# A change to a kernel

A Trainium2 kernel in raw Bass. Each change is traced through the code before it is run; then its result is given, and at the end why.

## The inputs

From the reference program:

~~~python
D_MODEL = 1024
BATCH = 1
SEQ = 256
DEPTH = 2
CTX_LEN = 256
GRID_W = 64
EPS = 1e-6
SSM_WIDTH = 512
SSM_GROUP = 16
SSM_GROUPS = SSM_WIDTH // SSM_GROUP
SSM_STATE = 64
DT_MIN = 0.001
DT_MAX = 0.1
RET_WIDTH = 512
RET_HEADS = 4
RET_HEAD_DIM = RET_WIDTH // RET_HEADS
RET_CHUNK = 128
ROPE_BASE = 10000.0
PEER_HEADS = 8
PEER_NKEYS = 128
PEER_EXPERTS = PEER_NKEYS * PEER_NKEYS
PEER_DKEY = 128
PEER_TOPK = 16
PEER_BLOCK = 128
IN_COLS = SSM_WIDTH + 4 * RET_WIDTH + 2 * D_MODEL
IN_SPLITS = (SSM_WIDTH, SSM_WIDTH + RET_WIDTH, SSM_WIDTH + 2 * RET_WIDTH,
             SSM_WIDTH + 3 * RET_WIDTH, SSM_WIDTH + 4 * RET_WIDTH,
             SSM_WIDTH + 4 * RET_WIDTH + D_MODEL)
kernel_name = "hybrid_s5_retention_peer_diffusion_trunk"
~~~

The reference program's inputs, by name, type and shape:

~~~text
x: float32 [1, 256, 1024]
c: float32 [1, 1024]
ctx: float32 [1, 256, 1024]
c_ctx: float32 [1024]
w_mod: float32 [2, 1024, 6144]
b_mod: float32 [2, 6144]
norm1_g: float32 [2, 1024]
norm2_g: float32 [2, 1024]
w_in: float32 [2, 1024, 4608]
ssm_B_re: float32 [2, 32, 64, 16]
ssm_B_im: float32 [2, 32, 64, 16]
ssm_C_re: float32 [2, 32, 16, 64]
ssm_C_im: float32 [2, 32, 16, 64]
ssm_D: float32 [2, 512]
ssm_lam_re_f: float32 [2, 32, 64]
ssm_lam_im_f: float32 [2, 32, 64]
ssm_log_dt_f: float32 [2, 32]
ssm_lam_re_b: float32 [2, 32, 64]
ssm_lam_im_b: float32 [2, 32, 64]
ssm_log_dt_b: float32 [2, 32]
w_ssm_glu: float32 [2, 512, 2048]
ret_decay_f: float32 [2, 4]
ret_decay_b: float32 [2, 4]
w_ret_up: float32 [2, 512, 1024]
w_out: float32 [2, 1024, 1024]
peer_w_q: float32 [2, 1024, 1024]
peer_sub_keys: float32 [2, 8, 2, 128, 64]
peer_u: float32 [2, 16384, 1024]
peer_v: float32 [2, 16384, 1024]
final_norm_g: float32 [1024]
~~~

## The kernel

This version passes the check below. Parts that the changes do not touch are left out, as marked.

~~~python
import math
from contextlib import ExitStack
import concourse.bass as bass
import numpy as np
from concourse import mybir
P = 128
DM = 1024
KD = DM // P
CTX, SEQ = 256, 256
TL = CTX + SEQ
DEPTH = 2
SSM = 512
# ... lines 13 to 15 left out
GRID_W = 64
EPS = 1e-6
NH, NK, TOPK = 8, 128, 16
# ... lines 19 to 21 left out
RING = 4
SLOT = 2048
MOD_UNITS = 24
FRONT_UNITS = 6
DIST_UNIT = 1
S5_ITER = 4
# ... lines 28 to 51 left out
S_LR, S_RHO, S_RHI, S_RLO, S_BR, S_BI = range(6)
# ... lines 53 to 55 left out
STAGES = [("mod", 0, 0)]
for _l in range(DEPTH):
    STAGES += [("norm1", _l, 0), ("front", _l, 0), ("s5", _l, 0), ("ret", _l, 0), ("merge", _l, 0)]
# ... lines 59 to 62 left out
def next_mod(stage):
    return {("route", 0, 1): 0, ("route", 0, 0): 1}.get(stage)
EARLY, LATE = 2 * MOD_UNITS // 6, 3 * MOD_UNITS // 6
# ... lines 66 to 71 stand in the diff
    return LAST if stage == ("route", 0, 1) else 0
def dense_tokens(l):
    return 384 if l < DEPTH - 1 else 192
# ... lines 75 to 77 left out
    return sum(gathers(m) for m in range(l))
def mean_bank(st):
    return 0 if passes_done(st) and st[0] != "norm2" else 7
# ... lines 81 to 87 stand in the diff
    for st in STAGES:
        out[st] = base
        base += units_of(st)
    return out
BASE = first_units()
# ... lines 93 to 117 left out
class Chain:
    def __init__(self, eng, sem):
        self.eng, self.sem, self.n, self.extra = eng, sem, 0, None
    def value(self):
        return self.n if self.extra is None else self.extra + self.n
    def link(self, ins):
        self.mark(ins)
        self.eng.wait_ge(self.sem, self.value())
# ... lines 126 to 133 left out
def build_program(nc, a, until=None):
    stages = STAGES if until is None else STAGES[:until]
    ctx = ExitStack()
    with ctx:
        def sb(name, shape, dt=F32, on=ctx):
            return on.enter_context(nc.sbuf_tensor(name, shape, dt))
        def sem(name):
            return ctx.enter_context(nc.semaphore(name))
        lend = ExitStack()
        xT = sb("xT", [P, KD, TL], on=lend)
        lend.close()
        lend = ExitStack()
        hLo0 = sb("hLo0", [P, KD, TL], F32R, on=lend)
        lend.close()
        lend = ExitStack()
# ... lines 149 to 157 left out
        lend = ExitStack()
        ring = sb("ring", [P, RING, SLOT], on=lend)
# ... lines 160 to 163 left out
        lend = ExitStack()
# ... lines 165 to 168 left out
        lend = ExitStack()
        hT = sb("hT", [P, KD, TL], on=lend)
        lend.close()
        lend = ExitStack()
# ... lines 173 to 175 left out
        lend = ExitStack()
# ... lines 177 to 181 left out
        lend = ExitStack()
        pj = sb("pj", [P, 24, TL], on=lend)
        lend.close()
        lend = ExitStack()
# ... lines 186 to 188 left out
        lend = ExitStack()
# ... lines 190 to 192 left out
        lend = ExitStack()
# ... lines 194 to 215 left out
        gk = sb("gk", [P, 2, 8, 9 * 16], on=sub)
        lend = ExitStack()
        hs1 = sb("hs1", [P, KD, TL], on=lend)
        lend.close()
        lend = ExitStack()
        hLo1 = sb("hLo1", [P, KD, TL], F32R, on=lend)
        lend.close()
        wk = sb("wk", [P, 2, 8, P], on=sub)
        kbar = sb("kbar", [P, 2, 240], on=sub)
        mk = sb("mk", [P, 8, P], on=sub)
        late = ExitStack()
        mrowL = sb("mrowL", [P, 3 * DM], on=late)
        late.close()
        u2 = sb("u2", [P, 2, 8, NC], on=sub)
        gst = sb("gst", [P, 2, 8, NC], on=sub)
        hx = sb("hx", [P, 2, 8, NC], on=sub)
        wA = sb("wA", [P, SLOT], F32R, on=sub)
        unat = pj[:, 20:24, :].rearrange("p a b -> p (a b)").rearrange("p (g r c) -> p g r c", r=4, c=16)
        ynat = gst[:, 1, :, :].rearrange("p g c -> p (g c)").rearrange("p (t c) -> p t c", t=T8)
        pmag = tab[:, :, :, :].rearrange("p a g c -> p (a g c)")[:, 0:NG * 17].rearrange("p (a b) -> p a b", b=17)
        sub.close()
        sub = ExitStack()
# ... lines 238 to 244 left out
        sub.close()
        sub = ExitStack()
# ... lines 247 to 323 left out
        ps = ctx.enter_context(nc.psum_tensor("ps", [P, 8, 512], F32))
# ... lines 325 to 329 left out
        x_held = sem("x_held")
        x_low_back, x_half_back, x_back = sem("x_low_back"), sem("x_half_back"), sem("x_back")
        stored = sem("stored")
        used = [sem(f"used{s}") for s in range(RING)]
        dve_own, act_own = sem("dve_own"), sem("act_own")
        cond_zero, cond_ready, mod_row, mod_col, mod_done = sem("cond_zero"), sem("cond_ready"), sem("mod_row"), sem("mod_col"), sem("mod_done")
        mod_out = sem("mod_out")
# ... lines 337 to 342 stand in the diff
        yn_ps, yn_ready, yt_ps = sem("yn_ps"), sem("yn_ready"), sem("yt_ps")
        sq_ready, mean_ready, std_ready, h_ready = sem("sq_ready"), sem("mean_ready"), sem("std_ready"), sem("h_ready")
        h_scaled = sem("h_scaled")
        proj_out = sem("proj_out")
# ... lines 347 to 378 left out
        hL = pj[:, 0:KD, 0:CTX]
        iota = cst[:, C_IOTA:C_IOTA + P]
# ... lines 381 to 388 stand in the diff
        def unit_used(eng, u, i=None, per=0):
            n = u // RING + 1
            eng.wait_ge(used[u % RING], n if i is None else i * (per // RING) + n)
        def slot(u, k, n):
            return ring[:, u % RING, 0:k * n].rearrange("p (k n) -> p k n", n=n)
        CREDIT = {s.name: n for s, n in ((mod_row, 4), (gate_ready, 4), (gate_ps, 4), (w_ready, 2))}
        def count(eng, s, n):
            eng.wait_ge(s, n + CREDIT[s.name])
        def scaled(l, k, s):
            return (hs1 if l else xT)[:, k, s]
# ... lines 399 to 416 left out
        def gather_arrived(eng, l, n, i):
            per = 8 * gathers(l) // (NK // RING)
            eng.wait_ge(gather_in[n % 2], i * per + 16 * ((gathers_before(l) + n) // 2 + 1))
        block = ctx.enter_context(nc.Block())
        @block.sync
        def _(sp):
            sp.dma_start(cst[:, :], a["consts"]).then_inc(const_in, 16)
            sp.dma_start(par[:, :], a["params"]).then_inc(const_in, 16)
            sp.dma_start(xT[:, :, :], a["x_t"]).then_inc(const_in, 16)
            def load(u, src, i=None, per=0):
                n = u // RING
                if i is None:
                    if n >= 1:
                        sp.wait_ge(used[u % RING], n)
                else:
                    sp.wait_ge(used[u % RING], i * (per // RING) + n)
                w = src.shape[-1]
                sp.dma_start(ring[:, u % RING, 0:w], src).then_inc(unit_in[u % RING], 16)
# ... lines 435 to 442 left out
            def load_in(l, k, i=None):
                e, n = BASE[("experts", l, 0)] + k, units_before(("experts", l, 0)) + k - RING
                if i is not None:
                    sp.wait_ge(a_ready, i * RING + (n + 1))
                    src = a["experts"][l, bass.ds(i * RING + k, 1)].rearrange("o p n -> (o p) n")
                else:
                    if k >= RING:
                        sp.wait_ge(a_ready, n + 1)
                    else:
                        sp.wait_ge(used[e % RING], e // RING)
                    src = a["experts"][l, k]
                sp.dma_start(ring[:, e % RING, 0:DM], src[:, 0:DM]).then_inc(u_in[e % RING], 16)
            def load_out(l, k, i=None):
                e = BASE[("experts", l, 0)] + k
                sp.wait_ge(used[e % RING], e // RING if i is None else i + e // RING)
                src = a["experts"][l, k] if i is None else a["experts"][l, bass.ds(i * RING + k, 1)].rearrange("o p n -> (o p) n")
                sp.dma_start(ring[:, e % RING, DM:2 * DM], src[:, DM:2 * DM]).then_inc(unit_in[e % RING], 16)
# ... lines 460 to 474 left out
            for st in stages:
                kind, l, h = st
                u = BASE[st]
                if kind == "mod":
                    stream(u, a["w_mod"][0, 0:EARLY], EARLY)
                elif kind == "front":
                    for k in range(FRONT_UNITS):
                        load(u + front_at(l, k), a["w_front"][l, k])
                        if l == 0:
                            for m in (2 * k, 2 * k + 1):
# ... lines 485 to 490 stand in the diff
                        sp.wait_ge(k_copied, n + 1)
                        scratch = a["k_scratch"][n]
                        sp.dma_start(scratch, kbar[:, :, :]).then_inc(k_out, 16)
                        sp.wait_ge(k_out, 16 * (n + 1))
                        for b in range(T8):
# ... lines 496 to 507 stand in the diff
                            load(u + 4 * i + 4, a["s5_bc"][l, i + 1])
                        taps(i)
                        load(u + 4 * i + 3, a["w_side"][l, 3 * i + 2])
                elif kind == "ret":
                    load(u, a["dist"])
# ... lines 513 to 515 left out
                elif kind == "route":
                    stream(u, a["w_q"][l], WQ_UNITS)
                    if h == 1:
                        sp.wait_ge(h_ready, KD * (norms_before(("norm2", l, h)) + 1))
                        sp.dma_start(keys[:, :, :], a["keys"][l]).then_inc(keys_in, 16)
# ... lines 521 to 533 left out
                elif kind == "experts" and l < DEPTH - 1:
                    back = a["gate_scratch"].rearrange("m p n t -> p m n t")
                    load_in(l, RING)
                    for b in range(NEAR // BACK):
                        experts_turns(l, RING + BACK * b, BACK // RING)
                        s_ = slice(BACK * b, BACK * (b + 1))
                        for parity in range(2):
                            sp.wait_ge(spill_out[parity], 8 * spills_before(st))
                        count(sp, w_ready, units_before(st) + BACK * (b + 1))
                        sp.dma_start(gateA[:, :, s_, :], back[:, :, s_, :]).then_inc(gate_back, 16)
# ... lines 544 to 550 left out
                elif kind == "final":
                    sp.wait_ge(fin_ready, KD)
                    sp.dma_start(a["out"], fout[:, :, :]).then_inc(stored, 16)
                    sp.wait_ge(stored, 16)
        @block.gpsimd
        def _(pool):
            def gather(l, k):
                at = NK - gathers(l) + k
                pool.indirect_dma_start(gbuf[:, k % 2, :], None, a[f"expert_rows{l}"],
                                        bass.IndirectOffsetOnAxis(gidx[:, at:at + 1], 0)).then_inc(gather_in[k % 2], 16)
            for st in stages:
                kind, l, h = st
                if kind == "route":
                    p = passes_before(st)
                    if h:
                        pool.wait_ge(h_ready, KD * (norms_before(("norm2", l, h)) + 1))
                        for k in range(TOPK):
                            last = pool.memset(nth[:, k, :], float(k))
# ... lines 569 to 575 stand in the diff
                    pool.wait_ge(gidx_ready, l + 1)
                    if l == DEPTH - 1:
                        for t_ in (gidx, gval):
# ... lines 579 to 583 left out
                    pool.wait_ge(x_held, 16 * (l + 1))
# ... lines 585 to 589 left out
                elif kind == "experts":
# ... lines 591 to 596 left out
                    pool.dma_start(xT[:, lo_, :], a["x_scratch"][:, lo_, :]).then_inc(x_low_back, 16)
                    pool.wait_ge(y_ready, l + 1)
                    pool.dma_start(xT[:, up_, mine], a["x_scratch"][:, up_, mine]).then_inc(x_half_back, 16)
                    pool.dma_start(xT[:, up_, other], a["x_scratch"][:, up_, other]).then_inc(x_back, 16)
                elif kind == "front" and l:
                    pool.wait_ge(nat_low, l + 1)
                    pool.wait_ge(proj_out, 18 * l + 3)
                    pool.tensor_tensor(hL, hHi[:, :, CTX:TL].bitcast(F32), hLo1[:, :, CTX:TL].bitcast(F32),
                                       ALU.add).then_inc(h_rebuilt, 1)
                elif kind == "ret" and l == 0:
                    pool.wait_ge(proj_out, 18)
                    pool.dma_start(xT[:, :, :], a["x_t"]).then_inc(x_again, 16)
        @block.tensor
        def _(pe):
            pe.wait_ge(const_in, 48)
            def mm(out, w, x, start, stop, **k):
                return pe.matmul(out, w, x, start=start, stop=stop, **k)
# ... lines 614 to 619 left out
            def mod_row_of(v, n, bank, cond, i=0):
# ... lines 621 to 627 left out
                last.then_inc(used[v % RING], 1)
# ... lines 629 to 632 left out
            def mod_columns(l, s0, s1, row, bank, begin=0):
                count(pe, mod_row, l * MOD_UNITS + MOD_UNITS // 6 * s1)
                for c in range(s0 * KD, s1 * KD):
                    at = (c - begin * KD) * P
                    last = mm(ps[:, bank, 2 * c:2 * c + 2], row[:, at:at + P], cst[:, C_SEL:C_SEL + 2], True, True)
                last.then_inc(mod_col, 1)
            for st in stages:
# ... lines 640 to 653 left out
                elif kind == "front":
                    for k in range(FRONT_UNITS):
                        f = u + front_at(l, k)
                        arrived(pe, f)
                        if k >= 2:
                            pe.wait_ge(proj_out, 18 * l + k - 1)
                        b = 2 * (k % 2)
                        high, low = front_high_at(k), elo[:, f % RING, :]
                        pe.wait_ge(fwh_ready, FRONT_UNITS * l + k + 1)
                        if k < 4:
# ... lines 664 to 672 left out
                            if k == 0:
                                for part in range(3):
                                    if part == 1:
                                        pe.wait_ge(fwl_ready, FRONT_UNITS * l + 1)
# ... lines 677 to 683 left out
                            else:
                                pe.wait_ge(fwl_ready, FRONT_UNITS * l + k + 1)
# ... lines 686 to 692 left out
                        else:
                            pe.wait_ge(fwl_ready, FRONT_UNITS * l + k + 1)
# ... lines 695 to 700 left out
                        last.then_inc(used[f % RING], 1)
                        if l == 0:
                            if k == 1:
                                pe.wait_ge(proj_out, 1)
# ... lines 705 to 708 left out
                elif kind == "s5":
                    lo, hi = layer_width(l)
                    w_ = hi - lo
                    pe.wait_ge(proj_out, 18 * l + FRONT_UNITS)
# ... lines 713 to 721 left out
                    def weights(i, c):
                        n = 4 * l + i
                        pe.wait_ge(q_ready, n + 1)
                        if c == 0:
                            pe.wait_ge(s_taken, n)
                        pe.wait_ge(w_copied, 2 * n + c)
                        for g in range(8):
# ... lines 729 to 735 stand in the diff
                        for g2 in range(2):
                            for pos, at, w, kern in ((0, 16, 112, B_BRE), (7, 128, 16, B_RE), (8, 0, 112, B_FRE)):
# ... lines 738 to 753 stand in the diff
                        pe.wait_ge(u2_copied, n + 1)
                        for c in range(2):
                            for g in range(8):
                                for d in range(2):
                                    last = mm(ps[HALF * d:HALF * d + HALF, 4 + c, NC * g:NC * g + NC],
# ... lines 759 to 772 stand in the diff
                        n = 4 * l + i
                        pe.wait_ge(yn_ready, n + 1)
                        if i + 1 < S5_ITER:
# ... lines 776 to 778 left out
                        for t in range(T8):
                            for h_ in range(2):
                                last = mm(ps[HALF * h_:HALF * h_ + HALF, 7, NC * t:NC * t + NC], ynat[:, t, :],
# ... lines 782 to 788 stand in the diff
                        w = slot(v, 2 * KD, P)
                        if l:
# ... lines 791 to 793 left out
                        for j in range(2):
                            for c in range(KD):
                                if l:
                                    last = mm(ps[:, b + j, 0:w_], w[:, j * KD + c, :], hL[:, c, :],
                                              c == 0, c == KD - 1)
                                else:
                                    high, low = side_high_at(3 * i + k), elo[:, v % RING, :]
                                    s_ = slice((j * KD + c) * P, (j * KD + c + 1) * P)
# ... lines 802 to 804 left out
                        last.then_inc(used[v % RING], 1)
                    def rotated():
                        pe.wait_ge(s_taken, 4 * (l + 1))
                        pe.wait_ge(proj_out, 18 * l + FRONT_UNITS + 2)
                        for j, src in enumerate((qT, kT)):
                            if j:
                                pe.wait_ge(ys_ready, 4 * (l + 1))
                            for hd in range(RH):
                                last = mm(ps[:, 4 + 2 * j + hd // 2, (hd % 2) * 256:(hd % 2) * 256 + 256],
# ... lines 814 to 820 stand in the diff
                    weights(0, 1)
                    for i in range(S5_ITER):
                        ahead = i + 1 < S5_ITER
# ... lines 824 to 828 left out
                        if ahead:
                            chunks(i + 1)
# ... lines 831 to 847 stand in the diff
                elif kind == "ret":
                    lo = layer_width(l)[0]
                    pe.wait_ge(proj_out, 18 * (l + 1) - 1)
                    pe.wait_ge(roped, 2 * (l + 1))
                    pe.wait_ge(ys_ready, 4 * (l + 1))
                    def outs(hd):
# ... lines 854 to 857 left out
                        for t in range(4):
                            last = mm(ob[:, CTX:TL], vN[:, t, hd * P:(hd + 1) * P], sd[:, hd % 2, t, :], t == 0, t == 3)
# ... lines 860 to 864 left out
                    for hd in range(RH):
                        b = 3 * ((hd + 1) % 2)
                        if hd == 1:
                            pe.wait_ge(proj_out, 18 * (l + 1))
# ... lines 869 to 898 left out
                elif kind == "merge":
                    lo, hi = layer_width(l)
                    w_ = hi - lo
# ... lines 902 to 905 left out
                    def products(j, parts):
# ... lines 907 to 917 left out
                        if 2 in parts:
                            last.then_inc(used[(u + j) % RING], 1)
# ... lines 920 to 930 left out
                    for j in range(OUT_UNITS):
# ... lines 932 to 944 left out
                        last.then_inc(used[v % RING], 1)
                elif kind == "route":
                    p = passes_before(st)
                    def queries(k, u=u, p=p, h=h):
# ... lines 949 to 958 left out
                        last.then_inc(used[(u + k) % RING], 1)
# ... lines 960 to 1091 left out
        def _(act):
            own = Chain(act, act_own)
            act.wait_ge(const_in, 48)
            def squares(st, sqb, lo, w):
                for k in range(KD):
# ... lines 1097 to 1100 left out
                    act.activation(sqb[:, k, :], xT[:, k, lo:lo + w], ACT.Square).then_inc(sq_ready, 1)
# ... lines 1102 to 1123 left out
            def front_high(l, k):
                f = BASE[("front", l, 0)] + front_at(l, k)
                arrived(act, f)
                act.activation(front_high_at(k), ring[:, f % RING, :], ACT.Copy).then_inc(fwh_ready, 1)
            def side_high(n):
# ... lines 1129 to 1132 left out
                act.activation(side_high_at(n), ring[:, v % RING, :], ACT.Copy).then_inc(swh_ready, 1)
# ... lines 1134 to 1143 left out
            def merge_high(l, n):
# ... lines 1145 to 1149 left out
                act.activation(mwH[:, n % 2, 0:w], ring[:, v % RING, 0:w], ACT.Copy).then_inc(mwh_ready, 1)
            for st in stages:
# ... lines 1152 to 1180 left out
                elif kind == "front":
                    front_high(l, 1)
                    in_order(l)
                    for k in range(FRONT_UNITS):
# ... lines 1185 to 1195 left out
                        if k == 0:
                            act.activation(dst[:, 0:2, :, :], ps[:, 0:2, 0:256].rearrange("p r (g c) -> p r g c", c=16), ACT.Copy)
                            act.activation(dst[:, 2:4, :, :], ps[:, 6:8, 0:256].rearrange("p r (g c) -> p r g c", c=16), ACT.Copy
                                           ).then_inc(proj_out, 1)
                        else:
                            act.activation(dst, src, ACT.Copy).then_inc(proj_out, 1)
# ... lines 1202 to 1218 left out
                elif kind == "s5":
                    lo, hi = layer_width(l)
                    w_ = hi - lo
# ... lines 1222 to 1231 left out
                    def weights_out(i, c):
                        n = 4 * l + i
                        act.wait_ge(w_ps, 2 * n + c + 1)
                        act.activation(wk[:, c, :, :].rearrange("p g x -> p (g x)"),
# ... lines 1236 to 1242 stand in the diff
                    def chunks_out(i):
                        n = 4 * l + i
                        act.wait_ge(u2_ps, n + 1)
                        act.activation(u2[:, 0, :, :].rearrange("p g c -> p (g c)"), ps[:, 7, :], ACT.Copy)
                        act.activation(u2[:, 1, :, :].rearrange("p g (h c) -> p (g h) c", h=2),
                                       ps[:, 7, :].rearrange("p (g c) -> p g c", c=NC // 2)[:, :, ::-1], ACT.Copy
                                       ).then_inc(u2_copied, 1)
                    def read_out(i):
                        n = 4 * l + i
                        act.wait_ge(yn_ps, n + 1)
# ... lines 1253 to 1255 left out
                    def columns_out(i):
                        n = 4 * l + i
                        act.wait_ge(yt_ps, n + 1)
# ... lines 1259 to 1265 stand in the diff
                    def decays():
                        dist = slot(BASE[("ret", l, 0)], 4, 512)
# ... lines 1268 to 1285 left out
                    for i in range(S5_ITER):
                        ahead = i + 1 < S5_ITER
# ... lines 1288 to 1293 left out
                        if ahead:
                            chunks_out(i + 1)
# ... lines 1296 to 1310 stand in the diff
                        side_out(2, i)
                        if ahead and not l:
                            side_high(3 * i + 4)
                            taps_out(i + 1)
                elif kind == "ret":
# ... lines 1316 to 1320 left out
                    act.wait_ge(proj_out, 18 * (l + 1))
# ... lines 1322 to 1348 left out
                    act.activation(pj[:, 8:24, lo:hi], pj[:, 8:24, lo:hi], ACT.Sigmoid).then_inc(gates_on, 1)
                elif kind == "merge":
                    lo, hi = layer_width(l)
                    w_ = hi - lo
                    def m_high(j):
                        act.wait_ge(m_ready, KD * l + j + 1)
                        act.activation(mH[:, j, 0:w_], mT[:, j, 0:w_], ACT.Copy).then_inc(mh_ready, 1)
                    act.wait_ge(yr_ready, 2 * (l + 1))
                    for j in range(MERGE_UNITS):
# ... lines 1358 to 1360 left out
                        act.activation(sgb[:, j % 2, 0:w_], ps[:, 2 + j % 2, 0:w_], ACT.Sigmoid).then_inc(sg_ready, 1)
# ... lines 1362 to 1448 left out
                elif kind == "experts":
                    ub = units_before(st)
                    actT = peer_tiles(l)[3]
                    def u_high(k, i):
# ... lines 1453 to 1455 left out
                        act.activation(ehi[:, k % 2, :], ring[:, (u + k) % RING, 0:DM], ACT.Copy).then_inc(uhi_ready, 1)
# ... lines 1457 to 1465 left out
                    def gathered(n, i):
                        act.wait_ge(dot_ready, i * turn + (gn + n + 1))
                        at, from_ = bass.ds(i * turn + n, 1), bass.ds(i * turn + (n + NK - gathers(l)), 1)
# ... lines 1469 to 1495 left out
        def _(dve):
# ... lines 1497 to 1529 left out
            def front_low(l, k):
                r = (BASE[("front", l, 0)] + front_at(l, k)) % RING
                dve.wait_ge(fwh_ready, FRONT_UNITS * l + k + 1)
                v.tensor_tensor(elo[:, r, :], ring[:, r, :], front_high_at(k).bitcast(F32), ALU.subtract).then_inc(fwl_ready, 1)
            def side_low(n):
                r = (BASE[("s5", 0, 0)] + 4 * (n // 3) + 1 + n % 3) % RING
                dve.wait_ge(swh_ready, n + 1)
                v.tensor_tensor(elo[:, r, :], ring[:, r, :], side_high_at(n).bitcast(F32), ALU.subtract).then_inc(swl_ready, 1)
            def merge_low(l, n):
                r, w = (BASE[("merge", l, 0)] + n) % RING, merge_width(n)
                dve.wait_ge(mwh_ready, (MERGE_UNITS + OUT_UNITS) * l + n + 1)
                v.tensor_tensor(elo[:, r, 0:w], ring[:, r, 0:w], mwH[:, n % 2, 0:w].bitcast(F32), ALU.subtract).then_inc(mwl_ready, 1)
            for st in stages:
# ... lines 1543 to 1613 left out
                elif kind == "front":
# ... lines 1615 to 1630 left out
                    br, bi = (s5p[:, k, lanes].unsqueeze(2).to_broadcast([P, NG, 9]) for k in (S_BR, S_BI))
# ... lines 1632 to 1641 left out
                elif kind == "s5":
                    lo, hi = layer_width(l)
                    w_ = hi - lo
# ... lines 1645 to 1647 left out
                    def phases(i):
                        n = 4 * l + i
                        t = mcst[:, M_T:M_T + NC].unsqueeze(1).to_broadcast([P, 8, NC])
# ... lines 1651 to 1657 left out
                        link(v.tensor_tensor(ph, four(t), four(group(S_RHI, i)), ALU.mult))
                        link(v.tensor_tensor(ph, ph, tn, ALU.subtract))
# ... lines 1660 to 1669 stand in the diff
                        x0, x1 = (scr[:, 2 * c:2 * c + 2, :].rearrange("p a (g k c) -> p (a g) k c", k=8, c=16) for c in range(2))
                        v.tensor_tensor(q0, br, pr, ALU.mult)
                        v.tensor_tensor(x0, bi, pi, ALU.mult)
                        v.tensor_tensor(q1, br, pi, ALU.mult)
                        link(v.tensor_tensor(x1, bi, pr, ALU.mult))
                        v.tensor_tensor(q0, q0, x0, ALU.subtract)
# ... lines 1676 to 1689 stand in the diff
                            v.tensor_tensor(x0, ci, pi, ALU.mult)
                            v.tensor_tensor(g1, cr, pi, ALU.mult)
                            link(v.tensor_tensor(x1, ci, pr, ALU.mult))
                            v.tensor_tensor(g0, g0, x0, ALU.subtract)
                            last = v.scalar_tensor_tensor(g1, g1, -1.0, x1, ALU.mult, ALU.subtract)
                            if at:
# ... lines 1696 to 1699 left out
                    def skips():
                        dve.wait_ge(mod_col, 2)
                        v.tensor_tensor(dsk[:, :, :], cst[:, C_DIAG:C_DIAG + 16].unsqueeze(1).to_broadcast([P, 16, 16]),
                                        par[:, N_D:N_D + 16].unsqueeze(2).to_broadcast([P, 16, 16]), ALU.mult).then_inc(d_ready, 1)
                    def states(i):
# ... lines 1705 to 1731 left out
                        f, b = slice(0, HALF), slice(HALF, P)
                        rev = lambda y: y.rearrange("p g (h c) -> p (g h) c", h=2)
                        for c, op in ((0, ALU.subtract), (1, ALU.add)):
                            v.tensor_tensor(hx[f, c, :, :], x[2 * c][f], x[2 * c + 1][f], op)
                            last = v.tensor_tensor(rev(hx[b, c, :, :])[:, :, ::-1], rev(x[2 * c][b]), rev(x[2 * c + 1][b]), op)
# ... lines 1737 to 1740 left out
                    kernel_out(0)
                    skips()
# ... lines 1743 to 1749 stand in the diff
                        if not l:
                            side_low(3 * i + 1)
                        if ahead:
                            phases(i + 1)
                            if not early:
# ... lines 1755 to 1757 left out
                        if ahead:
# ... lines 1759 to 1761 left out
                elif kind == "ret":
# ... lines 1763 to 1775 left out
                    for j, src in enumerate((qT, kT)):
# ... lines 1777 to 1782 left out
                        v.tensor_tensor(src[:, :, CTX:TL], src[:, :, CTX:TL], oT[:, :, 0:256], ALU.add).then_inc(roped, 1)
                        dve.wait_ge(roped, 2 * l + j + 1)
                    dve.wait_ge(decay_ready, l + 1)
                    v.tensor_tensor(decay[:, :, 1, :], decay[:, :, 1, :], dtmp[:, :, :], ALU.add).then_inc(used[u % RING], 1)
# ... lines 1787 to 1836 left out
                elif kind == "merge":
                    lo, hi = layer_width(l)
                    w_ = hi - lo
                    def m_low(j):
                        dve.wait_ge(mh_ready, KD * l + j + 1)
                        v.tensor_tensor(mL[:, j, 0:w_], mT[:, j, 0:w_], mH[:, j, 0:w_].bitcast(F32), ALU.subtract).then_inc(ml_ready, 1)
                    dve.wait_ge(gates_on, 2 * l + 2)
                    for j in range(MERGE_UNITS):
# ... lines 1845 to 1849 left out
                        v.tensor_tensor(mT[:, j, 0:w_], mt1[:, j % 2, 0:w_], mt2[:, j % 2, 0:w_], ALU.add).then_inc(m_ready, 1)
# ... lines 1851 to 1868 left out
                elif kind == "route":
# ... lines 1870 to 1939 left out
                    for s_ in range(2):
                        early = eq[:, s_, 0:TOPK // 2, 0:hw].rearrange("p k (j m) -> p k j m", j=TOPK // 2)
# ... lines 1942 to 1988 left out
                elif kind == "experts":
# ... lines 1990 to 2000 left out
                    def dot(n, i):
                        gather_arrived(dve, l, n, i)
                        at = bass.ds(i * per + n, 1)
# ... lines 2004 to 2006 left out
                    def add_row(n, i):
# ... lines 2008 to 2010 left out
                        at = bass.ds(i * per + n, 1)
                        v.scalar_tensor_tensor(yg[:, :], gbuf[:, n % 2, DM:2 * DM], gw[:, at], yg[:, :], ALU.mult, ALU.add
                                               ).then_inc(acc_done, 1)
                    def step(k, i, ahead, first=0):
# ... lines 2015 to 2029 left out
                        w_ = actT[:, b, :]
                        if l:
                            g = gate[:, bass.ds(i * RING + k, 1), :].rearrange("p o t -> p (o t)")
                        else:
                            g = gate[:, :, bass.ds(i * RING + k % NEAR, 1), :].rearrange("p m o t -> p m (o t)")
                            w_ = w_.rearrange("p (m t) -> p m t", t=8)
# ... lines 2036 to 2074 left out
def constants():
# ... lines 2076 to 2101 left out
    for d in range(P):
        at = (t // GRID_W if d < 64 else t % GRID_W).astype(np.float32) * freqs[d % 32]
# ... lines 2104 to 2122 left out
    out["w_side"] = tiles(np.concatenate([q, g, gs, gr], 2), 2).reshape(L, 12, P, 2048)
# ... lines 2124 to 2165 left out
def kernel(**inputs):
# ... lines 2167 to 2170 left out
    aps = {k: nc.dram_tensor(f"in_{k}", a.shape, F32, kind="ExternalInput").ap() for k, a in arrays.items()}
    aps["out"] = nc.dram_tensor("out_t", (P, KD, SEQ), F32, kind="ExternalOutput").ap()
    aps["x_scratch"] = nc.dram_tensor("x_scratch", (P, KD, TL), F32, kind="Internal").ap()
    aps["gate_scratch"] = nc.dram_tensor("gate_scratch", (384 // 8, P, NK - NEAR, 8), F32, kind="Internal").ap()
    aps["k_scratch"] = nc.dram_tensor("k_scratch", (4 * DEPTH, P, 2, 240), F32, kind="Internal").ap()
# ... lines 2176 to 2179 left out
~~~

## The check

Each version is built for the chip and then run in the instruction-level simulator with its race detector on. The run must end, and the outputs must be finite and agree with the reference within bounds. A version can fail by a data race, a semaphore race, a deadlock, NaN or inf, wrong values, a read of memory that it has not written, or a refusal by the build. The simulator fills memory that was never written with NaN and refuses most reads of bytes that still belong to an earlier tile.

## Change 1, to the kernel above

~~~diff
--- before.py
+++ after.py
@@ -66,6 +66,8 @@
 LAST = MOD_UNITS - EARLY - LATE
 def front_at(l, k):
     return 3 * k if l == 0 else k
+def side_at(l, k, i):
+    return BASE[("s5", l, 0)] + (3 * i + k if l else 4 * i + 1 + k)
 def late_at(m):
     return 3 * (m // 2) + 1 + m % 2
 def last_mod(stage):
@@ -81,7 +83,7 @@
 def out_bank(j):
     return 2 * (j % 2) if j else 6
 def units_of(stage):
-    return {"mod": EARLY, "front": FRONT_UNITS + LATE * (stage[1] == 0), "s5": 4 * S5_ITER, "ret": DIST_UNIT,
+    return {"mod": EARLY, "front": FRONT_UNITS + LATE * (stage[1] == 0), "s5": (3 if stage[1] else 4) * S5_ITER, "ret": DIST_UNIT,
             "merge": MERGE_UNITS + OUT_UNITS, "route": WQ_UNITS + last_mod(stage) + MOD_UNITS // 2 * (next_mod(stage) is not None), "experts": NK}.get(stage[0], 0)
 def first_units():
     base, out = 0, {}
@@ -337,6 +339,8 @@
         s5_lam, s5_angle, s5_trig = sem("s5_lam"), sem("s5_angle"), sem("s5_trig")
         pow_arg, pow_trig = sem("pow_arg"), sem("pow_trig")
         q_ready, g_ready, w_ps, w_copied = sem("q_ready"), sem("g_ready"), sem("w_ps"), sem("w_copied")
+        bc_in = [sem(f"bc_in{k}") for k in range(2)]
+        k_ps = sem("k_ps")
         d_ready, k_copied, k_out, m_in = sem("d_ready"), sem("k_copied"), sem("k_out"), sem("m_in")
         u2_ps, u2_copied, s_ps, s_taken, hx_ready = (
             sem("u2_ps"), sem("u2_copied"), sem("s_ps"), sem("s_taken"), sem("hx_ready"))
@@ -381,8 +385,17 @@
         eps = cst[:, C_EPS:C_EPS + 1]
         def sp_(k):
             return s5p[:, k, :] if k < 6 else s5w[:, k - 6, :]
-        def bc_part(u, n, w=1):
-            return ring[:, u % RING, n * P:(n + w) * P]
+        def bc_part(l, i, n, s=slice(0, P)):
+            if l:
+                return xT[:, 4 * (i % 2) + n // 2, (n % 2) * P + s.start:(n % 2) * P + s.stop]
+            return ring[:, (BASE[("s5", l, 0)] + 4 * i) % RING, n * P + s.start:n * P + s.stop]
+        def bc_arrived(eng, l, i):
+            if l:
+                eng.wait_ge(bc_in[i % 2], 16 * (i // 2 + 1))
+            else:
+                arrived(eng, BASE[("s5", l, 0)] + 4 * i)
+        def gk_at(l, i):
+            return pj[:, 0:16, 0:9 * 16].rearrange("p (c g) x -> p c g x", c=2) if l and i % 2 else gk[:, :, :, :]
         def arrived(eng, u, i=None, per=0):
             n = 16 * (u // RING + 1)
             eng.wait_ge(unit_in[u % RING], n if i is None else i * (16 * per // RING) + n)
@@ -485,6 +498,10 @@
                                 load(u + late_at(m), a["w_mod"][0, EARLY + m])
                     sp.wait_ge(h_ready, KD * (norms_before(("norm1", l, 0)) + 1))
                     sp.dma_start(mcst[:, :], a["mixer_consts"]).then_inc(mcst_in, 16)
+                    if l:
+                        for i in range(2):
+                            sp.dma_start(xT[:, 4 * i:4 * i + 4, 0:CTX], a["s5_bc"][l, i].rearrange("p (a b) -> p a b", b=CTX)
+                                         ).then_inc(bc_in[i], 16)
                 elif kind == "s5":
                     def taps(i):
                         n = 4 * l + i
@@ -496,12 +513,24 @@
                             src = scratch.rearrange("(j r) g x -> r g j x", j=4)[0:16, :, :, 16 * b:16 * b + P]
                             dst = mk[16 * b:16 * b + 16, :, :].rearrange("p (g j) x -> p g j x", g=2)
                             sp.dma_start(dst, src).then_inc(m_in, 16)
-                    load(u, a["s5_bc"][l, 0])
-                    for k in range(3):
-                        load(u + 1 + k, a["w_side"][l, k])
-                    load(u + 4, a["s5_bc"][l, 1])
-                    taps(0)
-                    for i in range(1, S5_ITER):
+                    if l:
+                        for k in range(4):
+                            load(u + k, a["w_side"][l, k])
+                        for i in range(S5_ITER):
+                            taps(i)
+                            if i + 2 < S5_ITER:
+                                sp.wait_ge(k_ps, i + 1)
+                                sp.dma_start(xT[:, 4 * (i % 2):4 * (i % 2) + 4, 0:CTX],
+                                             a["s5_bc"][l, i + 2].rearrange("p (a b) -> p a b", b=CTX)).then_inc(bc_in[i % 2], 16)
+                            for k in range(3 * i + 4, min(3 * i + 7, 3 * S5_ITER)):
+                                load(u + k, a["w_side"][l, k])
+                    else:
+                        load(u, a["s5_bc"][l, 0])
+                        for k in range(3):
+                            load(u + 1 + k, a["w_side"][l, k])
+                        load(u + 4, a["s5_bc"][l, 1])
+                        taps(0)
+                    for i in range(1, S5_ITER if l == 0 else 1):
                         load(u + 4 * i + 1, a["w_side"][l, 3 * i])
                         load(u + 4 * i + 2, a["w_side"][l, 3 * i + 1])
                         if i + 1 < S5_ITER:
@@ -569,7 +598,8 @@
                         last.then_inc(nth_ready, 1)
                     if p + 1 == routes_by(l):
                         pool.wait_ge(h_ready, KD * (norms_before(("norm2", l, h)) + 1))
-                        pool.dma_start(a["x_scratch"], xT[:, :, :]).then_inc(x_held, 16)
+                        kept = slice(CTX if l else 0, TL)
+                        pool.dma_start(a["x_scratch"][:, :, kept], xT[:, :, kept]).then_inc(x_held, 16)
                 elif kind == "gates":
                     gb, first = groups_before(st), NK - gathers(l)
                     idxT = peer_tiles(l)[1]
@@ -729,7 +759,7 @@
                             last = pe.transpose(ps[:, 4 + g // 4, (g % 4) * P:(g % 4) * P + P], qk[:, c, g, :], ident)
                         last.then_inc(w_ps, 1)
                     def taps(i):
-                        n, v = 4 * l + i, u + 4 * i
+                        n, kernels = 4 * l + i, gk_at(l, i)
                         pe.wait_ge(g_ready, n + 1)
                         pe.wait_ge(d_ready, l + 1)
                         pe.wait_ge(yn_ready, n)
@@ -738,16 +768,16 @@
                                 for c in range(2):
                                     for j in range(4):
                                         g = 4 * g2 + j
-                                        b_ = ring[:, v % RING, (kern + c) * P + 16 * g:(kern + c) * P + 16 * g + 32]
+                                        b_ = bc_part(l, i, kern + c, slice(16 * g, 16 * g + 32))
                                         o = g2 * 256 + 16 * pos
-                                        last = mm(ps[32 * j:32 * j + 32, 6, o:o + w], b_, gk[:, c, g, at:at + w],
+                                        last = mm(ps[32 * j:32 * j + 32, 6, o:o + w], b_, kernels[:, c, g, at:at + w],
                                                   c == 0, c == 1 and pos != 7)
                                 if pos == 7:
                                     for j in range(4):
                                         o = g2 * 256 + 16 * pos
                                         mm(ps[32 * j:32 * j + 32, 6, o:o + 16], ident[:, 32 * j:32 * j + 32],
                                            dsk[:, 2 * n + g2, :], False, True)
-                        last.then_inc(used[v % RING], 1)
+                        last.then_inc(k_ps if l else used[(u + 4 * i) % RING], 1)
                     def drive(i):
                         n = 4 * l + i
                         pe.wait_ge(w_copied, 2 * (n + 1))
@@ -759,14 +789,14 @@
                                               wk[:, c, g, HALF * d:HALF * d + HALF], u2[:, d, g, :], True, True)
                         last.then_inc(s_ps, 1)
                     def read(i):
-                        n = 4 * l + i
+                        n, kernels = 4 * l + i, gk_at(l, i)
                         pe.wait_ge(m_in, 128 * (n + 1))
                         pe.wait_ge(hx_ready, n + 1)
                         for g in range(4):
                             for k in range(3):
                                 for h_ in range(2):
                                     q = 4 * h_ + g
-                                    w_, x_ = (u2[:, 0, q, :], mk[:, q, :]) if k == 0 else (hx[:, k - 1, q, :], gk[:, k - 1, q, 0:P])
+                                    w_, x_ = (u2[:, 0, q, :], mk[:, q, :]) if k == 0 else (hx[:, k - 1, q, :], kernels[:, k - 1, q, 0:P])
                                     last = mm(ps[HALF * h_:HALF * h_ + HALF, 6, g * P:g * P + P], w_, x_, k == 0, k == 2)
                         last.then_inc(yn_ps, 1)
                     def columns(i):
@@ -782,7 +812,7 @@
                                           ident[:, NC * h_:NC * h_ + NC], True, True)
                         last.then_inc(yt_ps, 1)
                     def side(k, i):
-                        v = u + 4 * i + 1 + k
+                        v = side_at(l, k, i)
                         arrived(pe, v)
                         pe.wait_ge(proj_out, 18 * l + FRONT_UNITS + 3 * i + max(k - 1, 0))
                         b = 2 * (k % 2)
@@ -814,7 +844,7 @@
                                           cst[:, C_PERM:C_PERM + P], src[:, hd, CTX:TL], True, True)
                             last.then_inc(rope_ps, 1)
                     chunks(0)
-                    arrived(pe, u)
+                    bc_arrived(pe, l, 0)
                     weights(0, 0)
                     pe.wait_ge(mod_out, 1)
                     taps(0)
@@ -831,17 +861,15 @@
                         if not l:
                             side(1, i)
                         if ahead:
-                            arrived(pe, u + 4 * (i + 1))
-                        if ahead and not l:
+                            bc_arrived(pe, l, i + 1)
                             weights(i + 1, 0)
                         columns(i)
                         if not ahead:
                             rotated()
-                        if ahead and l:
-                            weights(i + 1, 0)
-                            taps(i + 1)
                         if ahead:
                             weights(i + 1, 1)
+                        if ahead and l:
+                            taps(i + 1)
                         side(2, i)
                         if ahead and not l:
                             taps(i + 1)
@@ -1236,7 +1264,10 @@
                                        ps[:, 4:6, :].rearrange("p b x -> p (b x)"), ACT.Copy).then_inc(w_copied, 1)
                     def taps_out(i):
                         n = 4 * l + i
-                        unit_used(act, u + 4 * i)
+                        if l:
+                            act.wait_ge(k_ps, i + 1)
+                        else:
+                            unit_used(act, u + 4 * i)
                         act.wait_ge(k_out, 16 * n)
                         src = ps[:, 6, :].rearrange("p (g x) -> p g x", g=2)[:, :, 0:240]
                         act.activation(kbar[:, :, :], src, ACT.Copy).then_inc(k_copied, 1)
@@ -1259,7 +1290,7 @@
                         act.activation(uT[:, i, :].rearrange("p (c t) -> p c t", t=T8),
                                        ps[:, 7, :].rearrange("p (t c) -> p c t", t=T8), ACT.Copy).then_inc(ys_ready, 1)
                     def side_out(k, i):
-                        unit_used(act, u + 4 * i + 1 + k)
+                        unit_used(act, side_at(l, k, i))
                         b = 2 * (k % 2)
                         act.activation(pj[:, 6 * i + 2 * k:6 * i + 2 * k + 2, lo:hi], ps[:, b:b + 2, 0:w_],
                                        ACT.Copy).then_inc(proj_out, 1)
@@ -1296,15 +1327,14 @@
                             tables(i + 1)
                         if not l:
                             side_out(1, i)
-                        if ahead and not l:
+                        if ahead:
                             weights_out(i + 1, 0)
                         columns_out(i)
-                        if ahead and l:
-                            weights_out(i + 1, 0)
-                            taps_out(i + 1)
                         if ahead:
                             weights_out(i + 1, 1)
-                        if ahead and not l:
+                        if ahead and l:
+                            taps_out(i + 1)
+                        elif ahead:
                             side_high(3 * i + 3)
                         if not ahead:
                             decays()
@@ -1660,10 +1690,10 @@
                         link(v.tensor_tensor(ph, ph, four(tmp), ALU.add))
                         v.tensor_scalar(ph, ph, 0.5, -0.5, ALU.min, ALU.max).then_inc(phase_ready, 1)
                     def kernel_in(i):
-                        n, v_ = 4 * l + i, u + 4 * i
-                        arrived(dve, v_)
+                        n = 4 * l + i
+                        bc_arrived(dve, l, i)
                         dve.wait_ge(w_ps, 2 * n)
-                        br, bi = (bc_part(v_, k).rearrange("p (g c) -> p g c", c=16).unsqueeze(2).to_broadcast([P, 8, 8, 16])
+                        br, bi = (bc_part(l, i, k).rearrange("p (g c) -> p g c", c=16).unsqueeze(2).to_broadcast([P, 8, 8, 16])
                                   for k in (B_RE, B_IM))
                         pr, pi = (pw[:, c, 8 * i:8 * i + 8, 0:8].unsqueeze(3).to_broadcast([P, 8, 8, 16]) for c in range(2))
                         q0, q1 = (qk[:, c, :, :].rearrange("p g (k c) -> p g k c", c=16) for c in range(2))
@@ -1676,14 +1706,18 @@
                         v.tensor_tensor(q1, q1, x1, ALU.add).then_inc(q_ready, 1)
                         dve.wait_ge(q_ready, n + 1)
                     def kernel_out(i):
-                        n, v_ = 4 * l + i, u + 4 * i
-                        dve.wait_ge(yn_ps, n)
+                        n, kernels = 4 * l + i, gk_at(l, i)
+                        if l and i:
+                            dve.wait_ge(proj_out, 18 * l + 2)
+                            dve.wait_ge(yn_ps, n - 1)
+                        else:
+                            dve.wait_ge(yn_ps, n)
                         for at, k in ((0, 8), (8, 1)):
-                            cr, ci = (bc_part(v_, m).rearrange("p (g c) -> p g c", c=16).unsqueeze(2).to_broadcast([P, 8, k, 16])
+                            cr, ci = (bc_part(l, i, m).rearrange("p (g c) -> p g c", c=16).unsqueeze(2).to_broadcast([P, 8, k, 16])
                                       for m in (B_CRE, B_CIM))
                             pr, pi = (pw[:, c, 8 * i:8 * i + 8, 8 + at:8 + at + k].unsqueeze(3).to_broadcast([P, 8, k, 16])
                                       for c in range(2))
-                            g0, g1 = (gk[:, c, :, 16 * at:16 * at + 16 * k].rearrange("p g (k c) -> p g k c", c=16) for c in range(2))
+                            g0, g1 = (kernels[:, c, :, 16 * at:16 * at + 16 * k].rearrange("p g (k c) -> p g k c", c=16) for c in range(2))
                             x0, x1 = (scr[:, 2 * c:2 * c + 2, :].rearrange("p a b -> p (a b)")[:, 0:128 * k]
                                       .rearrange("p (g k c) -> p g k c", k=k, c=16) for c in range(2))
                             v.tensor_tensor(g0, cr, pr, ALU.mult)
@@ -1743,7 +1777,7 @@
                     if not l:
                         side_low(0)
                     for i in range(S5_ITER):
-                        ahead, early = i + 1 < S5_ITER, l > 0 and i > 0
+                        ahead, early = i + 1 < S5_ITER, l > 0
                         if ahead and early:
                             kernel_in(i + 1)
                         states(i)
~~~

### Trace

1. The diff in order.
- `side_at`: ring units of `w_side`, dense (3i+k) in layer 1.
- `units_of`: s5 becomes 12 units in layer 1, so later bases drop by 4.
- Semaphores `bc_in[0..1]` and `k_ps` are new.
- `bc_part`, `bc_arrived`, `gk_at`: in layer 1 the s5_bc data sits in `xT[:, 4*(i%2)..+3, 0:CTX]`, and the odd-i `gk` sits in `pj[:, 0:16, 0:144]`.
- SP front: two DMAs into xT. SP s5: a new layer-1 load order.
- Pool: `x_scratch` is saved for `kept` tokens only.
- PE: `taps`, `read`, `side` use the new places (bank 6, banks 0 to 3); in layer 1 `taps(i+1)` moves after `weights(i+1, 1)`.
- ACT: `taps_out` waits on `k_ps`; `side_out` and the order of `weights_out` follow.
- DVE: `kernel_in`/`kernel_out` use the new places; `yn_ps` is relaxed to n-1 for l=1, i>0; `early` holds for i=0 too.

2. Units. Layer 1 uses sides 0..11, and `side_at(1,2,3)` = u+11. SP first loads u+0..u+3; then i=0 gives 4,5,6, i=1 gives 7,8,9, i=2 gives 10,11, and i=3 gives `range(13, 12)`, which is empty. All 12 are loaded once. Twelve is a multiple of RING=4, so the later bases keep their slots. This closes.

3. SP against PE: is there a cycle? After `taps(0)`, SP waits `k_ps >= 1`, then loads up to u+6, whose slot is that of u+2, released by `side(2,0)`. PE reaches `side(2,0)` after `taps(1)`. PE's `taps(1)` needs `g_ready` for n=5, from DVE, and `bc_in[1] >= 16`, started during front. ACT's `taps_out(1)` needs `k_out >= 80`, reached by SP's `taps(0)` with n=4. None of these needs SP beyond u+5. The i=2 parameters are loaded after `k_ps >= 1`, before SP can block on u+6. No cycle shows in the printed lines.

4. `kernel_in(1)` before `states(0)`: it waits `w_ps >= 10`. `weights(0,1)` raises `w_ps` to 10 and stands before PE's loop, so it does not need `states(0)`. It closes.

5. xT as the bc buffer. SP waits `h_ready` for all KD pieces of norm1 in layer 1 before the DMAs, and from there `scaled` reads `hs1`, not xT. One load is 4×256 = 1024 columns, eight 128-wide parts. In `taps`, g=7 with an odd part reads columns 240:272, past CTX. Is that unwritten? It is inside the 512-column row and holds target-token x, finite. The extra 16 columns feed rows 16..31 of each 32-row block, and SP takes only `[0:16]` of them. Harmless. Reuse for i+2 waits `k_ps >= i+1`; `taps` waits `g_ready`, so the DVE reads of those parts are done as well. It closes.

6. `x_scratch` with `kept`: layer 1 writes tokens CTX:TL only. The later `lo_` copy reads all tokens, and the DRAM context half was written by layer 0's save, where `kept` starts at 0. Those bytes are not unwritten.

7. `gk_at(1,1)` is `pj[:, 0:16, 0:9 * 16]`. Its c=0 half is pj rows 0..7, columns 0..143; its c=1 half is rows 8..15. Who else uses those columns in layer 1? `side_out` writes `lo:hi`, the target half, so it does not meet them. `unat` is rows 20..23, clear. But `hL = pj[:, 0:KD, 0:CTX]` is rows 0..7, columns 0..255. The overlap is exact: 8 rows by 144 columns.

8. Is hL alive then? Pool writes it in layer 1's front stage: `pool.tensor_tensor(hL, hHi..., hLo1..., ALU.add).then_inc(h_rebuilt, 1)`, after `proj_out >= 21`. PE's `side` with l=1 reads `hL[:, c, :]` for all eight c, and it is called for k=0,1,2 at i=0..3. So hL is needed through `side(2,3)`, the last side product. Nothing printed rebuilds it.

9. When does `kernel_out` write there? For i=1 and i=3. Its waits are `proj_out >= 18*l + 2` = 20 and `yn_ps >= n - 1`. For i=1, n=5, that is `yn_ps >= 4`, met by layer 0. For i=3, n=7, it is `yn_ps >= 6`, met by `read(1)`. The wait for 20 is one below the 21 that Pool itself waits for, so it does not cover Pool's write of hL, and neither wait names `h_rebuilt` or a side product.

10. Are PE's reads ordered with the write some other way? Take `kernel_out(3)`, on DVE in iteration 2. DVE passes `states(2)` before it, which uses the result of `drive(2)`. PE reads hL in `side(0,2)` and `side(1,2)`, whose calls for layer 1 are in left-out lines around the loop head, near `drive(i)`. If those calls follow `drive(2)`, no printed wait of `kernel_out(3)` covers them: `read(2)` would come later on PE and `kernel_out(3)` no longer waits for it. Then a PE read and a DVE write of rows 0..7, columns 0..143 run unordered. In iteration 0 it is the same with `kernel_out(1)`, and Pool's write joins in unless PE has already learned of `h_rebuilt`, itself or through another engine, before `drive(0)`. The Trainium skill's architecture page says that engines run in parallel and synchronize only through semaphores, so program position gives no order.

11. If the left-out calls all stand before `drive(i)`, is the kernel saved? `side(2,0)` is printed after `taps(1)`, and `taps(1)` waits for `g_ready` of `kernel_out(1)`. So `side(2,0)` reads hL after the overwrite, on every schedule: columns 0..143 of all eight chunks hold kernel products. The same holds for every side at i=1,2,3. These projections feed the gates of layer 1, so the output is wrong even without a race.

12. The remaining places. `kernel_out(2)` writes the true `gk` after `yn_ps >= 5`, which is `read(0)`, its previous user; fine. `kernel_out(3)` waits for `read(1)`, the previous user of the pj copy; fine for `gk` itself. Bank 6: `taps(i+1)` waits `yn_ready`, as before.

13. Weighing. The overlap of odd `gk` with live hL is certain. Wrong values follow on every schedule, but they would be seen only at the end. An unordered pair is met earlier, during the run: the relaxed `yn_ps` wait leaves the DVE write against PE's side reads of the same iteration. Its exact place depends on left-out calls near `drive`, whose natural position is ahead of the sides. The forecast is a data race, with wrong values as the alternative.

Verdict before the run: it fails with a data race (chance of passing: 4 in 100).

### Result

The version failed with a data race.

~~~text
RaceCondition: Single-core race (core 0)
WRITE(pj) without proper synchronization with prior op READ(pj) which is PE instruction #9376, but this WRITE is only synchronized with PE instructions through #9351.
Prior Instruction I-6640 :  PE Matmult out=[dt.float32@ps_set+1536:[[4096, 128], [1, 256]]] in=[dt.float32@pj_set:[[12288, 128], [1, 256]], dt.float32@ring_set+5120:[[8192, 128], [1, 128]]] start_tensor_calc=True stop_tensor_calc=False tile_size=(128, 128) tile_position=(0, 0) 
Current Instruction I-13527 : DVE TensorTensor wait:S[yn_ps]>=4 out=[dt.float32@pj_set:[[12288, 128], [512, 8], [1, 128]]] in=[dt.float32@xT_set+3584:[[4096, 128], [16, 8], [0, 8], [1, 16]], dt.float32@pw_set+144:[[1088, 128], [17, 8], [1, 8], [0, 16]]] op=AluOpType.mult 
~~~

## Why change 1 failed

Another version passed the same check. Against the failing version (the hunks that bear on the fault; 3 others are left out):

~~~diff
--- before.py
+++ after.py
@@ -231,6 +231,9 @@
         u2 = sb("u2", [P, 2, 8, NC], on=sub)
         gst = sb("gst", [P, 2, 8, NC], on=sub)
         hx = sb("hx", [P, 2, 8, NC], on=sub)
+        lend = ExitStack()
+        gkx = sb("gkx", [P, 8, 9 * 16], on=lend)
+        lend.close()
         wA = sb("wA", [P, SLOT], F32R, on=sub)
         unat = pj[:, 20:24, :].rearrange("p a b -> p (a b)").rearrange("p (g r c) -> p g r c", r=4, c=16)
         ynat = gst[:, 1, :, :].rearrange("p g c -> p (g c)").rearrange("p (t c) -> p t c", t=T8)
@@ -395,7 +398,9 @@
             else:
                 arrived(eng, BASE[("s5", l, 0)] + 4 * i)
         def gk_at(l, i):
-            return pj[:, 0:16, 0:9 * 16].rearrange("p (c g) x -> p c g x", c=2) if l and i % 2 else gk[:, :, :, :]
+            if l and i % 2:
+                return pj[:, 8:16, 0:9 * 16], gkx[:, :, :]
+            return gk[:, 0, :, :], gk[:, 1, :, :]
         def arrived(eng, u, i=None, per=0):
             n = 16 * (u // RING + 1)
             eng.wait_ge(unit_in[u % RING], n if i is None else i * (16 * per // RING) + n)
@@ -1708,7 +1713,7 @@
                     def kernel_out(i):
                         n, kernels = 4 * l + i, gk_at(l, i)
                         if l and i:
-                            dve.wait_ge(proj_out, 18 * l + 2)
+                            dve.wait_ge(proj_out, 18 * l + FRONT_UNITS)
                             dve.wait_ge(yn_ps, n - 1)
                         else:
                             dve.wait_ge(yn_ps, n)
~~~

`gk_at` in the failing version puts the odd kernels of layer 1 in `pj[:, 0:16, 0:9 * 16]`. Its c=0 half is rows 0..7, columns 0..143, inside `hL = pj[:, 0:KD, 0:CTX]`, which every layer-1 `side` product still reads.

The message names that pair. The DVE write goes to pj, so i is odd, and has `wait:S[yn_ps]>=4`, so n=5 and i=1 (`kernel_out(0)` waits for 4 too, but writes `gk`); pw offset 144 = 17·8+8 agrees. It is the first product in `kernel_out(1)`. The PE read writes ps+1536, bank 3, so b=2, j=1, k=1. `side(1,1)` lies behind `taps(1)`, which needs that kernel's `g_ready`, so the read belongs to `side(1, 0)`. `yn_ps >= 4` is met by layer 0 and `proj_out >= 20` by the front, so neither waits for this read.

The repair cures it. The c=0 half moves to `pj[:, 8:16, 0:9 * 16]` and the c=1 half to `gkx`, so hL keeps its bytes. The raised `proj_out` wait of 24 would not order this pair alone: `side_out` of the same product comes later.

The rule is the architecture page's: engines synchronize only through semaphores. A chip would likely be harmed too (not run): `side(2, 0)` follows `taps(1)` on PE and reads hL after the overwrite.

The trace in hindsight. Step 7 decided it, with "The overlap is exact: 8 rows by 144 columns"; steps 9 and 10 then gave the missing order, and the message confirms `yn_ps >= 4` for i=1. Step 10 led with i=2 and treated i=0 second; the run stopped at the i=0 pair. Its doubt over the left-out side calls is settled for `side(1, 0)`: the checker finds that read unordered with the write. Step 10's place for `kernel_out` after `states(2)` and step 13's "natural position" rested on left-out lines, as did step 7's target half for `lo:hi`. The Pool write suspected in step 10 is not the pair named. The second fault, step 11's overwritten hL, was not run to its values; the passing version has no such overlap.

To carry over. When a buffer is lent out of a larger tensor, list every other view of that tensor by rows and columns, and check that the last reader of each overlapping view comes before the first write through a semaphore.
